# A change to a kernel

A Trainium2 kernel in Tile. Each change is traced through the code before it is run; then its result is given, and at the end why.

## The inputs

From the reference program:

~~~python
D_MODEL = 1024
BATCH = 1
SEQ = 1024
DEPTH = 2
CHUNK = 64
N_META = 16
N_PAD = CHUNK - N_META
N_MIXERS = 2
RMS_EPS = 1e-6
L2_EPS = 1e-6
GDN_QK_HEADS = 8
GDN_V_HEADS = 16
GDN_HEAD_DIM = 128
GDN_CONV = 4
GDN_KEY_DIM = GDN_QK_HEADS * GDN_HEAD_DIM
GDN_VAL_DIM = GDN_V_HEADS * GDN_HEAD_DIM
GDN_QKV_DIM = 2 * GDN_KEY_DIM + GDN_VAL_DIM
GDN_IN = GDN_QKV_DIM + GDN_VAL_DIM + 2 * GDN_V_HEADS
ML_HEADS = 4
ML_QK_DIM = 128
ML_V_DIM = 256
ML_GATE_CAP = 15.0
ML_QK_TOT = ML_HEADS * ML_QK_DIM
ML_V_TOT = ML_HEADS * ML_V_DIM
ML_IN = 2 * ML_QK_TOT + 2 * ML_V_TOT + 2 * ML_HEADS
FFN_DIM = 2816
FFN_CONV = 3
N_GDN_LAYERS = (DEPTH + 1) // 2
N_ML_LAYERS = DEPTH // 2
kernel_name = "hybrid_gdn_mlstm_convffn_trunk"
_drawn_inputs = setup_inputs
def setup_inputs(seed: int = 0) -> dict:
    key = jax.random.key(seed)
    ks = jax.random.split(key, 20)
    f32 = jnp.float32
    nrm = lambda k, shape, s: jax.random.normal(k, shape, f32) * s
    x = nrm(ks[0], (BATCH, SEQ, D_MODEL), 1.0)
    meta_tokens = nrm(ks[1], (N_META, D_MODEL), 1.0)
    norm_w = 1.0 + nrm(ks[2], (DEPTH, 4, D_MODEL), 0.05)
    gdn_w_in = nrm(ks[3], (N_GDN_LAYERS, D_MODEL, GDN_IN), D_MODEL ** -0.5)
    gdn_conv_w = nrm(ks[4], (N_GDN_LAYERS, GDN_CONV, GDN_QKV_DIM), GDN_CONV ** -0.5)
    gdn_a_log = jnp.log(jax.random.uniform(ks[5], (N_GDN_LAYERS, GDN_V_HEADS), f32, 1.0, 16.0))
    dt = jnp.exp(jax.random.uniform(ks[6], (N_GDN_LAYERS, GDN_V_HEADS), f32, np.log(1e-3), np.log(1e-1)))
    gdn_dt_bias = dt + jnp.log(-jnp.expm1(-dt))
    gdn_norm_w = 1.0 + nrm(ks[7], (N_GDN_LAYERS, GDN_HEAD_DIM), 0.05)
    gdn_w_out = nrm(ks[8], (N_GDN_LAYERS, GDN_VAL_DIM, D_MODEL), GDN_VAL_DIM ** -0.5)
    ml_w_in = nrm(ks[9], (N_ML_LAYERS, D_MODEL, ML_IN), D_MODEL ** -0.5)
    ig_b = nrm(ks[10], (N_ML_LAYERS, ML_HEADS), 0.1)
    fg_b = jnp.linspace(3.0, 6.0, ML_HEADS, dtype=f32)[None] + nrm(ks[11], (N_ML_LAYERS, ML_HEADS), 0.1)
    ml_gate_b = jnp.concatenate([ig_b, fg_b], -1)
    ml_norm_w = 1.0 + nrm(ks[12], (N_ML_LAYERS, ML_V_TOT), 0.05)
    ml_w_out = nrm(ks[13], (N_ML_LAYERS, ML_V_TOT, D_MODEL), ML_V_TOT ** -0.5)
    ffn_w_up = nrm(ks[14], (DEPTH, D_MODEL, 2 * FFN_DIM), D_MODEL ** -0.5)
    ffn_conv_w = nrm(ks[15], (DEPTH, FFN_CONV, 2 * FFN_DIM), FFN_CONV ** -0.5)
    ffn_conv_b = nrm(ks[16], (DEPTH, 2 * FFN_DIM), 0.01)
    ffn_w_down = nrm(ks[17], (DEPTH, FFN_DIM, D_MODEL), FFN_DIM ** -0.5)
    return {"x": x, "meta_tokens": meta_tokens, "norm_w": norm_w,
            "gdn_w_in": gdn_w_in, "gdn_conv_w": gdn_conv_w, "gdn_a_log": gdn_a_log,
            "gdn_dt_bias": gdn_dt_bias, "gdn_norm_w": gdn_norm_w, "gdn_w_out": gdn_w_out,
            "ml_w_in": ml_w_in, "ml_gate_b": ml_gate_b, "ml_norm_w": ml_norm_w, "ml_w_out": ml_w_out,
            "ffn_w_up": ffn_w_up, "ffn_conv_w": ffn_conv_w, "ffn_conv_b": ffn_conv_b, "ffn_w_down": ffn_w_down}
def setup_inputs(seed=0):
    import zlib
    import numpy as np
    out = dict(_drawn_inputs(seed))
    spreads = {}
    factors = {'ffn_conv_b': 4.202}
    for name, (base, spread) in spreads.items():
        noise = np.random.default_rng([zlib.crc32(name.encode()), seed]).standard_normal(out[name].shape)
        drawn = base * np.exp(spread * noise) if base else spread * noise
        out[name] = __import__('jax').numpy.asarray(drawn.astype(out[name].dtype))
    for name, factor in factors.items():
        out[name] = (out[name] * factor).astype(out[name].dtype)
    return out
~~~

## The kernel

This version passes the check below. Parts that the changes do not touch are left out, as marked.

~~~python
from itertools import islice
import numpy as np
import concourse.bass as bass
import concourse.tile as tile
from concourse import mybir
from concourse.masks import make_identity
F32 = mybir.dt.float32
F32R = mybir.dt.float32r
F16 = mybir.dt.float16
AF = mybir.ActivationFunctionType
ALU = mybir.AluOpType
PSUM = bass.MemoryType.PSUM
DRAM = bass.MemoryType.DRAM
P = 128
D = 1024
KD = D // P
SEQ = 1024
NMETA = 16
NTOK = NMETA + SEQ
BS = 348
NB = 3
TP = NB * BS
CH = 116
NC_B = BS // CH
NCH = TP // CH
NQK = 8
NV = 16
GDN_COLS = 6176
GDN_T = 48
ML_H = 4
ML_T = 24
FFN = 2816
NF = FFN // P
EPS = 1e-6
LEVELS = (2, 4, 8, 16, 32, 64)
def weave(*parts):
    live = [[g, max(n, 1), 0] for g, n in parts]
    while live:
        p = min(live, key=lambda p: (p[2] + 0.5) / p[1])
        try:
            next(p[0])
            p[2] += 1
        except StopIteration:
            live.remove(p)
def run(g):
    for _ in g:
        pass
class Trunk:
    def __init__(self, tc, a):
        self.tc, self.nc, self.a = tc, tc.nc, a
    def page(self, tag, name, bufs, dt=F32):
        return self.pool.tile([P, BS], dt, tag=tag, name=name, bufs=bufs)
    def split_weights(self, src, name, km=None, cols=P):
        nc = self.nc
        n = km[0] * km[1] if km else KD
        hi = self.pw.tile([P, KD, P], F32R, tag="whi", name=f"whi_{name}")[:, :, :cols]
        lo = self.pw.tile([P, KD, P], F32R, tag="wlo", name=f"wlo_{name}")[:, :, :cols]
        half = n // 2
        for i in range(2):
            sl = slice(i * half, (i + 1) * half)
            raw = self.pw.tile([P, KD // 2, P], F32, tag="raw", name=f"raw_{name}_{i}", bufs=2)[:, :half, :cols]
            if km:
                kh = km[0] // 2
                nc.sync.dma_start(raw.rearrange("p (k m) c -> p k m c", k=kh), src[:, i * kh : (i + 1) * kh])
            else:
                nc.sync.dma_start(raw, src[:, sl])
            nc.scalar.copy(hi[:, sl], raw)
            nc.gpsimd.tensor_tensor(lo[:, sl], raw, hi[:, sl].bitcast(F32), ALU.subtract)
        return hi, lo
    def split_act(self, src, hi, lo, lo_engine=None):
        nc = self.nc
        nc.scalar.copy(hi, src)
        (lo_engine or nc.vector).tensor_tensor(lo, src, hi.bitcast(F32), ALU.subtract)
    def mm3(self, out, w, x, k0, start, stop):
        nc = self.nc
        nc.tensor.matmul(out, w[0], x[0], start=start, stop=False)
        nc.tensor.matmul(out, w[0], x[1], start=False, stop=False)
        nc.tensor.matmul(out, w[1], x[0], start=False, stop=stop)
    def project(self, w, b, name, rows=P):
        ps = self.ps.tile([P, 512], F32, tag="pj", name=f"pj_{name}_{b}", bufs=2)
        for k in range(KD):
            self.mm3(ps[:rows, :BS], (w[0][:, k, :], w[1][:, k, :]), self.x[b][k], k, k == 0, k == KD - 1)
        return ps[:rows, :BS]
    def rstd(self, ps, scale, eps, name, tag="rs", bufs=2):
        nc = self.nc
        t = self.page(tag, f"rs_{name}", bufs)
        nc.scalar.activation(t, ps, AF.Ln, bias=self.const(eps), scale=scale)
        nc.scalar.activation(t, t, AF.Exp, scale=-0.5)
        return t
    def const(self, v):
        return self.consts[v]
    def scratch(self, name):
        return self.page("ast", name, 3)
    def feature_sum(self, pages, name):
        nc = self.nc
        ps = self.ps.tile([P, 512], F32, tag="sp", name=f"fs_{name}", bufs=2)
        for m in range(0, len(pages), 2):
            sq = [self.scratch(f"sq_{name}_{m + i}") for i in range(2)]
            for i in range(2):
                nc.scalar.activation(sq[i], pages[m + i], AF.Square)
            nc.gpsimd.tensor_tensor(sq[0], sq[0], sq[1], ALU.add)
            nc.tensor.matmul(ps[:, :BS], self.ones, sq[0], start=m == 0, stop=m + 2 == len(pages))
        return ps[:, :BS]
    def pre_norm(self, hs, b, row, name):
        nc = self.nc
        out = []
        for m in range(KD):
            hi = self.page("A", f"xh_{name}_{b}_{m}", 48, F32R)
            lo = self.page("A", f"xl_{name}_{b}_{m}", 48, F32R)
            w = self.nw[:, row, m : m + 1]
            nc.scalar.activation(hi, hs[m], AF.Copy, scale=w)
            nc.vector.scalar_tensor_tensor(lo, hs[m], w, hi.bitcast(F32), ALU.mult, ALU.subtract)
            out.append((hi, lo))
        return out, self.rstd(self.feature_sum(hs, f"{name}{b}"), 1.0 / D, EPS, f"{name}{b}", "rx", 3)
    def boundary(self, mix, b, post, pre, name):
        nc = self.nc
        hs = []
        for m in range(KD):
            h = self.fp.tile([P, BS], F32, tag="hs", name=f"hs_{name}_{b}_{m}", bufs=KD)
            nc.sync.dma_start(h, self.hs_src[b][m])
            hs.append(h)
        r = self.rstd(self.feature_sum(mix, f"o{name}{b}"), 1.0 / D, EPS, f"o{name}{b}")
        last = pre is None
        new_src = []
        for m in range(KD):
            nc.vector.scalar_tensor_tensor(mix[m], mix[m], self.nw[:, post, m : m + 1], r, ALU.mult, ALU.mult)
            (nc.vector if m % 2 else nc.gpsimd).tensor_tensor(hs[m], hs[m], mix[m], ALU.add)
            if last:
                t0 = max(NMETA - b * BS, 0)
                t1 = min(NTOK - b * BS, BS)
                o0 = b * BS + t0 - NMETA
                nc.sync.dma_start(self.a["out"][m * P : (m + 1) * P, o0 : o0 + t1 - t0], hs[m][:, t0:t1])
            else:
                d = self.pd.tile([P, BS], F32, tag=f"hs_{name}_{b}_{m}", name=f"hsd_{name}_{b}_{m}", bufs=1)
                nc.sync.dma_start(d, hs[m])
                new_src.append(d)
        if last:
            return None
        self.new_src.append(new_src)
        return self.pre_norm(hs, b, pre, name)
    def out_group(self, g, ks, last, w, inputs, acc, name, post, pre, tag):
        nc = self.nc
        n = len(ks)
        def slab(mp):
            t = self.split_weights(
                w[ks[0] : ks[0] + n, :, 2 * mp : 2 * mp + 2, :].rearrange("k p m c -> p k m c"), f"{name}{g}_{mp}", (n, 2)
            )
            return t
        def unit(b, m, t):
            ps = self.ps.tile([P, 512], F32, tag="pj", name=f"op_{name}_{g}_{b}_{m}", bufs=2)
            for i, k in enumerate(ks):
                self.mm3(ps[:, :BS], (t[0][:, 2 * i + m % 2, :], t[1][:, 2 * i + m % 2, :]), inputs(k, b), i, i == 0, i == n - 1)
            if g == 0:
                acc[b][m] = self.page(tag, f"acc_{name}_{b}_{m}", self.bufs[tag])
                nc.vector.tensor_copy(acc[b][m], ps[:, :BS])
            else:
                with self.tc.high_priority(3000 if last else 0):
                    nc.vector.tensor_tensor(acc[b][m], acc[b][m], ps[:, :BS], ALU.add)
        slabs = [slab(mp) for mp in range(KD // 2)]
        if last:
            self.new_src, nxt = [], []
            ins = nc.scalar.preload_act_table_set("natural_log_exp_and_others")
            self.order(ins, self.last_act)
        for b in range(NB):
            for m in range(KD):
                unit(b, m, slabs[m // 2])
                yield
            if last:
                nxt.append(self.boundary(acc[b], b, post, pre, name))
        if last:
            self.hs_src = self.new_src
            self.x, self.r = zip(*nxt) if pre is not None else (None, None)
    def gate_rows(self, w, b, name):
        row = self.core.tile([P, BS], F32, tag="e", name=f"grow_{name}_{b}", bufs=3)[:32]
        self.nc.vector.tensor_tensor(row, self.project(w, b, f"g{name}", rows=32), self.r[b][:32], ALU.mult)
        return row
    def gates_columns(self, rows, name):
        nc = self.nc
        cols = self.core.tile([CH, BS], F32, tag="att", name=f"gcol_{name}", bufs=4)[:, : NCH * 32]
        pt = self.ps.tile([P, 512], F32, tag="sp", name=f"gt_{name}", bufs=2)
        for c in range(NCH):
            row = rows[c // NC_B][:, c % NC_B * CH : (c % NC_B + 1) * CH]
            nc.tensor.transpose(pt[:CH, c * 32 : (c + 1) * 32], row, self.ident[:32, :32])
        nc.vector.tensor_copy(cols, pt[:CH, : NCH * 32])
        return cols.rearrange("p (c g) -> p c g", g=32)
    def pair(self, n, name, tag="att"):
        t = self.core.tile([CH, BS], F32, tag=tag, name=name, bufs=4)
        return t[:, :n], t[:, n : 2 * n]
    def log1p_exp_neg_abs(self, x, u, z, z2, p):
        nc = self.nc
        nc.scalar.activation(u, x, AF.Abs)
        nc.scalar.activation(u, u, AF.Exp, scale=-1.0)
        nc.vector.tensor_scalar(z, u, 2.0, None, ALU.add)
        nc.vector.reciprocal(z, z)
# ... lines 195 to 202 left out
    def decay_tables(self, g, li, n, name):
        nc = self.nc
        w = n * NCH
        mk = lambda s, p=CH: self.tp.tile([p, n, NCH], F32, tag=f"dt_{s}", name=f"dt_{s}_{name}", bufs=1)
        f = lambda t: t.rearrange("p h c -> p (h c)")
        pg = self.ps.tile([P, 512], F32, tag="sp", name=f"cum_{name}", bufs=2)
        nc.tensor.matmul(pg[:CH, :w], self.tri, g, start=True, stop=True)
        G, s1, nE, kt, gt = mk("G"), mk("s1"), mk("nE"), mk("kt"), mk("gt", P)
        nc.vector.tensor_copy(f(G), pg[:CH, :w])
        pl = self.ps.tile([P, 512], F32, tag="sp", name=f"tot_{name}", bufs=2)
        nc.tensor.matmul(pl[:, :w], self.ones[:CH, :], g, start=True, stop=True)
        nc.scalar.activation(f(gt), pl[:, :w], AF.Exp)
        nc.vector.tensor_tensor(f(s1), li, f(G), ALU.subtract)
        nc.vector.tensor_tensor(f(kt), pl[:CH, :w], f(s1), ALU.add)
        nc.scalar.activation(f(kt), f(kt), AF.Exp)
# ... lines 218 to 220 left out
    def decay_block(self, tb, li, h, b, name, rows_bias=None):
        nc = self.nc
        pr = self.ps.tile([P, 512], F32, tag="sp", name=f"row_{name}", bufs=2)
# ... lines 224 to 226 left out
        eG = self.core.tile([P, BS], F32, tag="e", name=f"eG_{name}", bufs=3)
        nc.scalar.activation(eG, pr[:, :BS], AF.Exp)
        E = self.core.tile([CH, BS], F32, tag="e", name=f"E_{name}", bufs=3)
        for c in range(NC_B):
            cc = b * NC_B + c
            sl = slice(c * CH, (c + 1) * CH)
            nc.vector.tensor_scalar(E[:, sl], pr[:CH, sl], tb["s1"][:, h, cc : cc + 1], li[:, h, cc : cc + 1], ALU.add, ALU.min)
        nc.scalar.activation(E, E, AF.Exp)
        return E, eG
    def score_block(self, lhs, rhs, mask, name):
        nc = self.nc
        ps = self.ps.tile([P, 512], F32, tag="sp", name=f"sc_{name}", bufs=2)
        for c in range(NC_B):
            sl = slice(c * CH, (c + 1) * CH)
            nc.tensor.matmul(ps[:CH, sl], lhs[:, sl], rhs[:, sl], start=True, stop=True)
        out = self.core.tile([CH, BS], F32, tag=f"sc_{name[:2]}", name=f"scs_{name}", bufs=1)
        v = lambda t: t.rearrange("p (c i) -> p c i", c=NC_B)
        nc.vector.tensor_tensor(v(out), v(ps[:CH, :BS]), mask.unsqueeze(1).broadcast_to([CH, NC_B, CH]), ALU.mult)
        return out
    def gdn_gates(self, rows):
        nc = self.nc
        cols = self.gates_columns(rows, "gdn")
        w = NV * NCH
        hc = lambda t: t.rearrange("p (h c) -> p h c", c=NCH)
        swap = lambda lo: cols[:, :, lo : lo + NV].rearrange("p c h -> p h c")
        bx, ax = self.pair(w, "gd_x")
        u, z = self.pair(w, "gd_u")
        z2, p = self.pair(w, "gd_p")
        g, _ = self.pair(w, "gd_g", "qd")
        lb = self.tp.tile([CH, NV, NCH], F32, tag="lb", name="gd_lb", bufs=1)
        nc.vector.tensor_copy(hc(bx), swap(0))
        nc.vector.tensor_tensor(hc(ax), swap(NV), self.dtb.unsqueeze(2).broadcast_to([CH, NV, NCH]), ALU.add)
        self.log1p_exp_neg_abs(bx, u, z, z2, p)
        lbf = lb.rearrange("p h c -> p (h c)")
        nc.vector.scalar_tensor_tensor(lbf, bx, 0.0, p, ALU.min, ALU.subtract)
        self.log1p_exp_neg_abs(ax, u, z, z2, p)
        nc.vector.scalar_tensor_tensor(g, ax, 0.0, p, ALU.max, ALU.add)
        nc.vector.tensor_tensor(hc(g), hc(g), self.nea.unsqueeze(2).broadcast_to([CH, NV, NCH]), ALU.mult)
        return lb, self.decay_tables(g, lbf, NV, "gdn")
    def gdn(self):
        a = self.a
        self.o_src = {}
        self.pages_of = {}
        self.blocks = {}
        n_all = NQK * NB
        tiles = lambda h: [h, NQK + h, 2 * NQK + 2 * h, 2 * NQK + 2 * h + 1, 32 + 2 * h, 32 + 2 * h + 1]
        def project(n):
            h, part = divmod(n, NB)
            if part < 2:
                if h + 1 < NQK:
                    t = tiles(h + 1)
                    yield from self.gdn_project(h + 1, t[2 * part : 2 * part + 2], 2 * part)
                    if part == 1:
                        self.burst([y for i in range(4) for y in self.pages_of[h + 1, i]], self.last, AF.Silu)
            elif h + 1 < NQK:
                yield from self.gdn_project(h + 1, tiles(h + 1)[4:], 4)
                self.burst([y for i in (4, 5) for y in self.pages_of[h + 1, i]], self.last, AF.Silu)
        wg = self.split_weights(a["gdn_gate_w"], "gdn_gates", None, 32)
        t0 = tiles(0)
        ws = [self.split_weights(a["gdn_w_in"][t], f"gi{t}") for t in t0[:3]]
        rows = []
        for b in range(NB):
            rows.append(self.gate_rows(wg, b, "gdn"))
            for i in range(3):
                self.gdn_unit(0, i, t0[i], ws[i], b)
        lb, tb = self.gdn_gates(rows)
        run(self.gdn_project(0, t0[3:4], 3))
        self.burst([y for i in range(4) for y in self.pages_of[0, i]], self.last, AF.Silu)
        def first():
            yield from self.gdn_project(0, tiles(0)[4:], 4)
            self.burst([y for i in (4, 5) for y in self.pages_of[0, i]], self.last, AF.Silu)
        weave((self.gdn_prepare(0, tb, lb), 13), (first(), 6))
        out = self.gdn_out([0, 1, 2])
        for n in range(n_all):
            parts = [(self.gdn_recur(n, tb), 15)]
            if n + 1 < n_all:
                parts.insert(0, (self.gdn_prepare(n + 1, tb, lb), 13))
            if n:
                parts.append((self.gdn_finish(n - 1), 2))
            parts.append((project(n), 6) if n < n_all - NB else (islice(out, 16), 16))
            weave(*parts)
        weave((self.gdn_finish(n_all - 1), 2), (out, 24))
    def conv(self, pool, ps, y, taps, bias, key, b, name, bufs):
        nc = self.nc
        K = taps.shape[1]
        u = pool.tile([P, K - 1 + BS], F32, tag="u", name=f"u_{name}", bufs=bufs)
        nc.vector.tensor_tensor(u[:, K - 1 :], ps, self.r[b], ALU.mult)
        old = self.tails.pop(key, None)
        if old is None:
            nc.gpsimd.memset(u[:, : K - 1], 0.0)
        else:
            nc.gpsimd.tensor_copy(u[:, : K - 1], old)
        if b < NB - 1:
            tail = pool.tile([P, K - 1], F32, tag="tail", name=f"tail_{name}", bufs=6)
            nc.gpsimd.tensor_copy(tail, u[:, BS:])
            self.tails[key] = tail
        nc.scalar.activation(y, u[:, K - 1 :], AF.Identity, scale=taps[:, K - 1 : K], bias=0.0 if bias is None else bias)
        for j in range(K - 2, -1, -1):
            ins = nc.vector.scalar_tensor_tensor(y, u[:, j : j + BS], taps[:, j : j + 1], y, ALU.mult, ALU.add)
        return ins
    def gdn_unit(self, h, i, t, w, b):
        nc = self.nc
        ps = self.project(w, b, f"gi{t}")
        y = self.page("C", f"gy_{t}_{b}", self.c_pages)
        self.pages_of.setdefault((h, i), []).append(y)
        if i >= 4:
            self.last = nc.vector.tensor_tensor(y, ps, self.r[b], ALU.mult)
        else:
            self.last = self.conv(self.core, ps, y, self.cw[:, t, :], None, t, b, f"g{t}_{b}", 2)
    def gdn_project(self, h, tiles, i0):
        for i, t in enumerate(tiles):
            w = self.split_weights(self.a["gdn_w_in"][t], f"gi{t}")
            for b in range(NB):
                self.gdn_unit(h, i0 + i, t, w, b)
                yield
    def burst(self, pages, after, func):
        tc, nc = self.tc, self.nc
        with tc.high_priority(100000):
            prev = after
            for y in pages:
                ins = nc.scalar.activation(y, y, func)
                self.order(ins, prev)
                prev = ins
            self.last_act = nc.scalar.preload_act_table_set("natural_log_exp_and_others")
            self.order(self.last_act, prev)
    def order(self, later, earlier):
        self.tc.add_manual_dep(
            later.ins,
            earlier.ins.name,
            mybir.DependencyInfo(mybir.DependencyClass.NoSync, mybir.DependencyReason.DATA),
            reason="issue order",
        )
    def gdn_prepare(self, n, tb, lb):
        nc, core = self.nc, self.core
        h, b = divmod(n, NB)
        q, k = self.pages_of[h, 0][b], self.pages_of[h, 1][b]
        nm = f"{h}_{b}"
        ksq = self.scratch(f"ksq_{nm}")
        nc.scalar.activation(ksq, k, AF.Square)
        ps = self.ps.tile([P, 512], F32, tag="sp", name=f"kn_{nm}", bufs=2)
        nc.tensor.matmul(ps[:, :BS], self.ones, ksq, start=True, stop=True)
        rk = self.rstd(ps[:, :BS], 1.0, EPS, f"k{nm}")
        nc.vector.tensor_tensor(k, k, rk, ALU.mult)
        yield
        kk = self.score_block(k, k, self.m_strict, f"kk{nm}")
        yield
        qk = self.score_block(k, q, self.m_incl, f"qk{nm}")
        yield
        at, qd, invs = [], [], []
        XT = [None, None]
        for i in range(2):
            vh = 2 * h + i
            E, eG = self.decay_block(tb, lb, vh, b, f"{vh}_{b}")
            invs.append(self.inverse(kk, E, f"{vh}_{b}", i, XT))
            next(invs[i])
            att = core.tile([CH, BS], F32, tag="att", name=f"att_{vh}_{b}", bufs=4)
            nc.gpsimd.tensor_tensor(att, qk, E, ALU.mult)
            at.append(att)
            qe = core.tile([P, BS], F32, tag="qd", name=f"qd_{vh}_{b}", bufs=4)
            nc.gpsimd.tensor_tensor(qe, q, eG, ALU.mult)
            qd.append(qe)
            yield
        while invs:
            for g in list(invs):
                if next(g, 1):
                    invs.remove(g)
            yield
        self.blocks[n] = (at, qd, XT)
    def gdn_recur(self, n, tb):
        nc, core = self.nc, self.core
        h, b = divmod(n, NB)
        q, k, v0, v1 = [self.pages_of[h, i][b] for i in range(4)]
        at, qd, XT = self.blocks[n]
        nm = f"{h}_{b}"
# ... lines 401 to 403 left out
        def turn(c):
            cc = b * NC_B + c
            sl = slice(c * CH, (c + 1) * CH)
            kts[c] = core.tile([CH, 2, P], F32, tag="ktb", name=f"ktb_{nm}_{c}", bufs=2)
            vts[c] = core.tile([CH, 2, P], F32, tag="vt", name=f"vt_{nm}_{c}", bufs=2)
            pt = self.ps.tile([P, 512], F32, tag="sp", name=f"tr_{nm}_{c}", bufs=2)
            for i, t in enumerate((k, v0, v1)):
                nc.tensor.transpose(pt[:CH, i * P : (i + 1) * P], t[:, sl], self.ident)
            nc.scalar.copy(vts[c], pt[:CH, P : 3 * P].rearrange("p (i d) -> p i d", i=2))
            nc.vector.tensor_tensor(
                kts[c],
                pt[:CH, :P].unsqueeze(1).broadcast_to([CH, 2, P]),
                tb["kt"][:, 2 * h : 2 * h + 2, cc : cc + 1].broadcast_to([CH, 2, P]),
                ALU.mult,
            )
        o = core.tile([P, 2, BS], F32, tag="o", name=f"o_{nm}", bufs=2)
        def outputs(c, S, wv):
            sl = slice(c * CH, (c + 1) * CH)
            po = self.ps.tile([P, 512], F32, tag="sp", name=f"oc_{nm}_{c}", bufs=2)
            for i in range(2):
                os = po[:, i * CH : (i + 1) * CH]
                if S is not None:
                    nc.tensor.matmul(os, S[:, i, :], qd[i][:, sl], start=True, stop=False)
                nc.tensor.matmul(os, wv[:, i, :], at[i][:, sl], start=S is None, stop=True)
            nc.scalar.copy(o[:, :, sl], po[:, : 2 * CH].rearrange("p (i t) -> p i t", i=2))
        waiting = None
        turn(0); turn(1)
        yield
        for c in range(NC_B):
            S = self.S
            cc = b * NC_B + c
            sl = slice(c * CH, (c + 1) * CH)
            cn = f"{nm}_{c}"
            if S is None:
                r = [vts[c][:, i, :] for i in range(2)]
            else:
                ps = self.ps.tile([P, 512], F32, tag="sp", name=f"ks_{cn}", bufs=2)
                nc.tensor.matmul(ps[:CH, : 2 * P], k[:, sl], S.rearrange("p i d -> p (i d)"), start=True, stop=True)
                r = []
                for i in range(2):
                    rt = core.tile([CH, P], F32, tag=f"r{i}", name=f"r{i}_{cn}", bufs=1)
                    nc.vector.scalar_tensor_tensor(
                        rt, ps[:CH, i * P : (i + 1) * P], tb["nE"][:, 2 * h + i, cc : cc + 1], vts[c][:, i, :], ALU.mult, ALU.add
                    )
                    r.append(rt)
                yield
            pw = self.ps.tile([P, 512], F32, tag="sp", name=f"w_{cn}", bufs=2)
            for i in range(2):
                nc.tensor.matmul(pw[:CH, i * P : (i + 1) * P], XT[i][:, sl], r[i], start=True, stop=True)
            wv = core.tile([CH, 2, P], F32, tag="wv", name=f"wv_{cn}", bufs=2)
            nc.vector.tensor_copy(wv.rearrange("p i d -> p (i d)"), pw[:CH, : 2 * P])
            if c + 2 < NC_B:
                turn(c + 2)
            yield
            if cc < NCH - 1:
                pn = self.ps.tile([P, 512], F32, tag="sp", name=f"S_{cn}", bufs=2)
                for i in range(2):
                    nc.tensor.matmul(pn[:, i * P : (i + 1) * P], kts[c][:, i, :], wv[:, i, :], start=True, stop=True)
                Sn = core.tile([P, 2, P], F32, tag="S", name=f"St_{cn}", bufs=2)
                if S is None:
                    nc.vector.tensor_copy(Sn.rearrange("p i d -> p (i d)"), pn[:, : 2 * P])
                else:
                    for i in range(2):
                        nc.vector.scalar_tensor_tensor(
                            Sn[:, i, :], S[:, i, :], tb["gt"][:, 2 * h + i, cc : cc + 1], pn[:, i * P : (i + 1) * P], ALU.mult, ALU.add
                        )
                self.S = Sn
# ... lines 471 to 477 left out
        qsq = core.tile([P, BS], F32, tag="qsq", name=f"qsq_{nm}", bufs=1)
        nc.scalar.activation(qsq, q, AF.Square, scale=float(np.sqrt(P * EPS * P)))
        self.blocks[n] = (o, qsq)
    def gdn_finish(self, n):
        h, b = divmod(n, NB)
        o, qsq = self.blocks.pop(n)
        for i in range(2):
            vh = 2 * h + i
            z = self.pages_of[h, 4 + i][b]
            self.finish_head([o[:, i, :]], [z], [self.gnw], qsq, vh, b, 1.28e-10, f"{vh}_{b}")
            yield
    def finish_head(self, os, zs, ws, extra, k0, b, eps, name):
# ... lines 490 to 492 left out
        for i, o in enumerate(os):
            sq = self.scratch(f"osq_{name}_{i}")
            nc.scalar.activation(sq, o, AF.Square)
            if acc is not None:
                nc.gpsimd.tensor_tensor(sq, sq, acc, ALU.add)
            acc = sq
        ps = self.ps.tile([P, 512], F32, tag="sp", name=f"on_{name}", bufs=2)
        nc.tensor.matmul(ps[:, :BS], self.ones, acc, start=True, stop=True)
        r = self.rstd(ps[:, :BS], 1.0 / (n * P), eps, f"on{name}")
        for i, o in enumerate(os):
# ... lines 503 to 505 left out
            d = self.pd.tile([P, BS], F32, tag=f"o_{self.sub}_{k0 + i}_{b}", name=f"od_{self.sub}_{k0 + i}_{b}", bufs=1)
            nc.sync.dma_start(d, y)
            self.o_src[k0 + i, b] = d
    def inverse(self, kk, E, name, par, out):
# ... lines 510 to 512 left out
        half = lambda tag, n, dt=F16: core.tile([CH, NC_B, CH], dt, tag=tag, name=f"{tag}_{name}", bufs=n)
# ... lines 514 to 516 left out
        A = core.tile([CH, BS], F32, tag="e", name=f"A_{name}", bufs=3)
# ... lines 518 to 520 left out
        I, Ib = self.i16, self.i16.unsqueeze(1).broadcast_to([CH, NC_B, CH])
        X, Z = half("X", 2), half("Z", 2)
        bank = lambda tag, n: self.ps.tile([P, 512], F32, tag=tag, name=f"{tag}_{name}_{n}", bufs=2)[:CH]
# ... lines 524 to 573 left out
        R = half("l0", 2)
# ... lines 575 to 580 left out
        XT = core.tile([CH, BS], F32, tag="XT", name=f"XT_{name}", bufs=4)
        nc.scalar.copy(XT, pf[:, :BS])
        out[par] = XT
    def ml_gates(self, rows):
# ... lines 585 to 588 left out
        li = self.tp.tile([CH, ML_H, NCH], F32, tag="li", name="mg_li", bufs=1)
# ... lines 590 to 592 left out
        p, _ = self.pair(w, "mg_p")
        for t, lo in ((lif, 0), (lf, ML_H)):
# ... lines 595 to 601 left out
    def mlstm(self):
        a = self.a
        self.o_src = {}
        self.pages_of = {}
        self.blocks = {}
        tiles = lambda h: [h, ML_H + h, 8 + 2 * h, 9 + 2 * h, 16 + 2 * h, 17 + 2 * h]
        def project(n):
            h, part = divmod(n, NB)
            if h + 1 < ML_H:
                yield from self.ml_project(h + 1, tiles(h + 1)[2 * part : 2 * part + 2], 2 * part)
                if part == 2:
                    self.burst([y for i in (4, 5) for y in self.pages_of[h + 1, i]], self.last, AF.Sigmoid)
        def first():
            yield from self.ml_project(0, t0[4:], 4)
            self.burst([y for i in (4, 5) for y in self.pages_of[0, i]], self.last, AF.Sigmoid)
        wg = self.split_weights(a["ml_gate_w"], "ml_gates", None, 32)
        t0 = tiles(0)
        ws = [self.split_weights(a["ml_w_in"][t], f"mi{t}") for t in t0[:3]]
        rows = []
        for b in range(NB):
            rows.append(self.gate_rows(wg, b, "ml"))
            for i in range(3):
                self.ml_unit(0, i, t0[i], ws[i], b)
        li, tb = self.ml_gates(rows)
        run(self.ml_project(0, t0[3:4], 3))
        n_all = ML_H * NB
        weave((self.ml_prepare(0, tb, li), 4), (first(), 6))
        out = self.ml_out([0])
        for n in range(n_all):
            parts = [(self.ml_recur(n, tb), 9), (project(n), 6) if n < n_all - NB else (islice(out, 8), 8)]
            if n + 1 < n_all:
                parts.insert(0, (self.ml_prepare(n + 1, tb, li), 4))
            if n:
                parts.append((self.ml_finish(n - 1), 1))
            weave(*parts)
        weave((self.ml_finish(n_all - 1), 1), (out, 1))
    def ml_unit(self, h, i, t, w, b):
        nc = self.nc
        ps = self.project(w, b, f"mi{t}")
        y = self.page("C", f"my_{t}_{b}", self.c_pages)
        self.pages_of.setdefault((h, i), []).append(y)
        if i == 0:
            self.last = nc.vector.scalar_tensor_tensor(y, ps, float(P) ** -0.5, self.r[b], ALU.mult, ALU.mult)
        else:
            self.last = nc.vector.tensor_tensor(y, ps, self.r[b], ALU.mult)
    def ml_project(self, h, tiles, i0):
        for i, t in enumerate(tiles):
            w = self.split_weights(self.a["ml_w_in"][t], f"mi{t}")
            for b in range(NB):
                self.ml_unit(h, i0 + i, t, w, b)
                yield
    def ml_prepare(self, n, tb, li):
        nc, core = self.nc, self.core
        h, b = divmod(n, NB)
        q, k = self.pages_of[h, 0][b], self.pages_of[h, 1][b]
        nm = f"{h}_{b}"
        qk = self.score_block(k, q, self.m_incl, f"mq{nm}")
        yield
        E, eG = self.decay_block(tb, li, h, b, f"m{nm}")
        at = core.tile([CH, BS], F32, tag="att", name=f"matt_{nm}", bufs=4)
        nc.gpsimd.tensor_tensor(at, qk, E, ALU.mult)
        qd = core.tile([P, BS], F32, tag="qd", name=f"mqd_{nm}", bufs=4)
        nc.gpsimd.tensor_tensor(qd, q, eG, ALU.mult)
        yield
        self.blocks[n] = (at, qd)
    def ml_recur(self, n, tb):
        nc, core = self.nc, self.core
        h, b = divmod(n, NB)
        k, v0, v1 = [self.pages_of[h, i][b] for i in (1, 2, 3)]
        at, qd = self.blocks[n]
        nm = f"{h}_{b}"
        if b == 0:
            self.S = None
        ktb = core.tile([CH, NC_B, P], F32, tag="ktb", name=f"mktb_{nm}", bufs=2)
        vt = core.tile([CH, NC_B, 3, P], F32, tag="vt", name=f"mvt_{nm}", bufs=2)
        nc.gpsimd.memset(vt[:, :, 2, :], 1.0)
        for c in range(NC_B):
            cc = b * NC_B + c
            sl = slice(c * CH, (c + 1) * CH)
            pt = self.ps.tile([P, 512], F32, tag="px", name=f"mtr_{nm}_{c}", bufs=2)
            for i, t in enumerate((k, v0, v1)):
                nc.tensor.transpose(pt[:CH, i * P : (i + 1) * P], t[:, sl], self.ident)
            nc.scalar.copy(vt[:, c, :2, :], pt[:CH, P : 3 * P].rearrange("p (i d) -> p i d", i=2))
            nc.vector.tensor_scalar(ktb[:, c, :], pt[:CH, :P], tb["kt"][:, h, cc : cc + 1], None, ALU.mult)
            yield
        o = core.tile([P, 3, BS], F32, tag="o", name=f"mo_{nm}", bufs=2)
        fl = lambda t: t.rearrange("p i d -> p (i d)")
        for c in range(NC_B):
            S = self.S
# ... lines 691 to 693 left out
            po = self.ps.tile([P, 512], F32, tag="pp", name=f"moc_{cn}", bufs=2)
# ... lines 695 to 701 left out
            if cc < NCH - 1:
                pn = self.ps.tile([P, 512], F32, tag="pp", name=f"mS_{cn}", bufs=2)
                nc.tensor.matmul(pn[:, : 3 * P], ktb[:, c, :], fl(vt[:, c, :, :]), start=True, stop=True)
                Sn = core.tile([P, 3, P], F32, tag="S", name=f"mSt_{cn}", bufs=2)
# ... lines 706 to 726 left out
    def gdn_out(self, groups):
        return self.mixer_out(groups, NV, self.a["gdn_w_out"], "go", 1, 2)
    def ml_out(self, groups):
        return self.mixer_out(groups, 2 * ML_H, self.a["ml_w_out"], "mo", 5, 6)
    def mixer_out(self, groups, nk, w_out, name, post, pre):
        nc = self.nc
        if groups[0] == 0:
# ... lines 734 to 746 left out
    def ffn(self, L, post, pre):
# ... lines 748 to 750 left out
        def unit(j, half, w, b):
            t = half * NF + j
            ps = self.project(w, b, f"fu{L}_{t}")
            y = self.fp.tile([P, BS], F32, tag="fy", name=f"fy_{L}_{t}_{b}", bufs=5)
# ... lines 755 to 764 left out
        weights = lambda j, half: self.split_weights(a["ffn_w_up"][L, half * NF + j], f"fu{L}_{half * NF + j}")
# ... lines 766 to 784 left out
    def ffn_constants(self, L):
        self.fcw = self.fp.tile([P, 2 * NF, 3], F32, name=f"fcw_{L}")
        self.fcb = self.fp.tile([P, 2 * NF], F32, name=f"fcb_{L}")
        self.nc.sync.dma_start(self.fcw, self.a["ffn_conv_w"][:, L])
        self.nc.sync.dma_start(self.fcb, self.a["ffn_conv_b"][:, L])
    def page_m(self, name, dt=F32):
        return self.fp.tile([P, BS], dt, tag="M", name=name, bufs=25)
    def run(self, ctx):
        tc, nc, a = self.tc, self.nc, self.a
        self.c_pages = 24
        self.bufs = dict(A=48, C=self.c_pages)
        self.pool = ctx.enter_context(tc.tile_pool(name="pages", bufs=1))
        self.pw = ctx.enter_context(tc.tile_pool(name="weights", bufs=4))
        self.pc = ctx.enter_context(tc.tile_pool(name="constants", bufs=1))
        self.pd = ctx.enter_context(tc.tile_pool(name="spill", bufs=1, space=DRAM))
        self.ps = ctx.enter_context(tc.tile_pool(name="psum", bufs=1, space=PSUM))
        pc = self.pc
        ld = lambda n, shape, dt=F32: self._load(n, shape, dt)
        self.ident = pc.tile([P, P], F32, name="ident")
        make_identity(nc, self.ident)
        self.ones = pc.tile([P, P], F32, name="ones")
        nc.vector.memset(self.ones, 1.0)
        self.i16 = pc.tile([CH, CH], F16, name="i16")
        nc.vector.tensor_copy(self.i16, self.ident[:CH, :CH])
        self.tri = ld("tri", [CH, CH])
        self.m_incl = ld("tri", [CH, CH], name="m_incl") if False else self.tri
        self.m_strict = ld("m_strict", [CH, CH])
        self.m0 = ld("m0", [CH, CH], F16)
        mw = a["mlev"].shape[1]
        ml = ld("mlev", [CH, mw], F16)
        self.mlev, o = [], 0
        for s in LEVELS:
            n = {2: 58, 4: 56, 8: 56, 16: 64, 32: 64, 64: 64}[s]
            self.mlev.append(ml[:, o : o + n])
            o += n
        self.nw = ld("norm_w", [P, 8, KD])
# ... lines 821 to 828 left out
        self.consts = {}
        vals = (EPS, 1.28e-10)
        ct = pc.tile([P, len(vals)], F32, name="cvals")
        for i, v in enumerate(vals):
            nc.vector.memset(ct[:, i : i + 1], v)
            self.consts[v] = ct[:, i : i + 1]
        self.hs_src = [[a["hs0"][b, m] for m in range(KD)] for b in range(NB)]
        def phase(name, bufs=1):
            return tc.tile_pool(name=name, bufs=bufs, reuse_waits="tile")
        first = []
        self.tails = {}
        for b in range(NB):
            hs = []
            for m in range(KD):
                h = self.page("C", f"hs_in_{b}_{m}", self.c_pages)
                nc.sync.dma_start(h, self.hs_src[b][m])
                hs.append(h)
            first.append(self.pre_norm(hs, b, 0, "in"))
        self.x, self.r = zip(*first)
        with phase("gdn_tables") as self.tp, phase("gdn_core") as self.core:
            self.plev = []
            for s in LEVELS:
                t = self.core.tile([CH, NC_B, CH], F16, tag=f"pl{s}", name=f"pl{s}", bufs=1)
                nc.gpsimd.memset(t, 0.0)
                self.plev.append(t)
            self.sub = "g"
            self.gdn()
        with phase("ffn0") as self.fp:
            self.ffn_constants(0)
            run(self.gdn_out([3]))
            self.ffn(0, 3, 4)
        with phase("ml_tables") as self.tp, phase("ml_core") as self.core:
            self.sub = "m"
            self.mlstm()
        with phase("ffn1") as self.fp:
            self.ffn_constants(1)
            run(self.ml_out([1]))
            self.ffn(1, 7, None)
    def _load(self, n, shape, dt=F32, name=None):
        t = self.pc.tile(shape, dt, name=name or f"c_{n}")
        self.nc.sync.dma_start(t, self.a[n])
        return t
def constants():
# ... lines 872 to 877 left out
    }
    parts = []
    for s in LEVELS:
        rows = np.arange(CH)[:, None]
        n = {2: 58, 4: 56, 8: 56, 16: 64, 32: 64, 64: 64}[s]
        cols = np.arange(CH + 64)
        cols = cols[(cols // s) % 2 == 0][:n][None, :]
        parts.append(((rows // (2 * s) == cols // (2 * s)) & ((rows // s) % 2 == 1)).astype(np.float16))
    c["mlev"] = np.concatenate(parts, 1)
    return c
def arrange(x, meta_tokens, norm_w, gdn_w_in, gdn_conv_w, gdn_a_log, gdn_dt_bias, gdn_norm_w, gdn_w_out, ml_w_in, ml_gate_b, ml_norm_w, ml_w_out, ffn_w_up, ffn_conv_w, ffn_conv_b, ffn_w_down):
    f = lambda t: np.ascontiguousarray(t)
    hs = np.concatenate([meta_tokens, x[0], np.zeros((TP - NTOK, D), x.dtype)], 0)
# ... lines 891 to 893 left out
    rows = lambda w: f(w.reshape(-1, P, KD, P))
# ... lines 895 to 914 left out
def build(nc, arrays):
    from contextlib import ExitStack
    a = {}
    for n, v in arrays.items():
        a[n] = nc.dram_tensor(f"in_{n}_dram", v.shape, mybir.dt.from_np(v.dtype), kind="ExternalInput").ap()
    a["out"] = nc.dram_tensor("out_0_dram", (D, SEQ), F32, kind="ExternalOutput").ap()
    with tile.TileContext(nc) as tc, ExitStack() as ctx:
        Trunk(tc, a).run(ctx)
def kernel(**inputs):
    import concourse.bacc as bacc
    from concourse.bass_utils import run_bass_kernel_spmd
    nc = bacc.Bacc("TRN2", target_bir_lowering=False, num_devices=1)
    arrays = arrange(**{n: np.asarray(v) for n, v in inputs.items()})
    build(nc, arrays)
    r = run_bass_kernel_spmd(nc, [{f"in_{n}_dram": v for n, v in arrays.items()}], core_ids=[0])
    out = r.results[0]["out_0_dram"]
    return np.ascontiguousarray(out.T)[None]
~~~

## The check

Each version is built for the chip and then run in the instruction-level simulator with its race detector on. The run must end, and the outputs must be finite and agree with the reference within bounds. A version can fail by a data race, a semaphore race, a deadlock, NaN or inf, wrong values, a read of memory that it has not written, or a refusal by the build. The simulator fills memory that was never written with NaN and refuses most reads of bytes that still belong to an earlier tile. Tile gives a tile its slot at its first write; tiles of one tag take their slots in the order in which the code first writes them, while other ready work may be reordered; a deadlock over slots is found when the kernel is built.

## Change 1, to the kernel above

~~~diff
--- before.py
+++ after.py
@@ -101,17 +101,30 @@
             nc.gpsimd.tensor_tensor(sq[0], sq[0], sq[1], ALU.add)
             nc.tensor.matmul(ps[:, :BS], self.ones, sq[0], start=m == 0, stop=m + 2 == len(pages))
         return ps[:, :BS]
-    def pre_norm(self, hs, b, row, name):
-        nc = self.nc
+    def pre_norm(self, hs, b, row, name, late):
+        nc = self.nc
+        r = None if late else self.rstd(self.feature_sum(hs, f"{name}{b}"), 1.0 / D, EPS, f"{name}{b}")
         out = []
         for m in range(KD):
             hi = self.page("A", f"xh_{name}_{b}_{m}", 48, F32R)
             lo = self.page("A", f"xl_{name}_{b}_{m}", 48, F32R)
             w = self.nw[:, row, m : m + 1]
-            nc.scalar.activation(hi, hs[m], AF.Copy, scale=w)
-            nc.vector.scalar_tensor_tensor(lo, hs[m], w, hi.bitcast(F32), ALU.mult, ALU.subtract)
+            if late:
+                nc.scalar.activation(hi, hs[m], AF.Copy, scale=w)
+                nc.vector.scalar_tensor_tensor(lo, hs[m], w, hi.bitcast(F32), ALU.mult, ALU.subtract)
+            else:
+                y = self.scratch(f"xs_{name}_{b}_{m}")
+                nc.vector.scalar_tensor_tensor(y, hs[m], w, r, ALU.mult, ALU.mult)
+                self.split_act(y, hi, lo, nc.gpsimd if m % 3 == 2 else nc.vector)
             out.append((hi, lo))
-        return out, self.rstd(self.feature_sum(hs, f"{name}{b}"), 1.0 / D, EPS, f"{name}{b}", "rx", 3)
+        if late:
+            r = self.rstd(self.feature_sum(hs, f"{name}{b}"), 1.0 / D, EPS, f"{name}{b}", "rx", 3)
+        return out, r
+    def take(self, out, ps, b):
+        r = self.r[b]
+        if r is None:
+            return self.nc.scalar.copy(out, ps)
+        return self.nc.vector.tensor_tensor(out, ps, r[: out.shape[0]], ALU.mult)
     def boundary(self, mix, b, post, pre, name):
         nc = self.nc
         hs = []
@@ -137,7 +150,7 @@
         if last:
             return None
         self.new_src.append(new_src)
-        return self.pre_norm(hs, b, pre, name)
+        return self.pre_norm(hs, b, pre, name, True)
     def out_group(self, g, ks, last, w, inputs, acc, name, post, pre, tag):
         nc = self.nc
         n = len(ks)
@@ -172,7 +185,7 @@
             self.x, self.r = zip(*nxt) if pre is not None else (None, None)
     def gate_rows(self, w, b, name):
         row = self.core.tile([P, BS], F32, tag="e", name=f"grow_{name}_{b}", bufs=3)[:32]
-        self.nc.vector.tensor_tensor(row, self.project(w, b, f"g{name}", rows=32), self.r[b][:32], ALU.mult)
+        self.take(row, self.project(w, b, f"g{name}", rows=32), b)
         return row
     def gates_columns(self, rows, name):
         nc = self.nc
@@ -310,7 +323,7 @@
         nc = self.nc
         K = taps.shape[1]
         u = pool.tile([P, K - 1 + BS], F32, tag="u", name=f"u_{name}", bufs=bufs)
-        nc.vector.tensor_tensor(u[:, K - 1 :], ps, self.r[b], ALU.mult)
+        self.take(u[:, K - 1 :], ps, b)
         old = self.tails.pop(key, None)
         if old is None:
             nc.gpsimd.memset(u[:, : K - 1], 0.0)
@@ -320,7 +333,7 @@
             tail = pool.tile([P, K - 1], F32, tag="tail", name=f"tail_{name}", bufs=6)
             nc.gpsimd.tensor_copy(tail, u[:, BS:])
             self.tails[key] = tail
-        nc.scalar.activation(y, u[:, K - 1 :], AF.Identity, scale=taps[:, K - 1 : K], bias=0.0 if bias is None else bias)
+        nc.scalar.activation(y, ps if self.r[b] is None else u[:, K - 1 :], AF.Identity, scale=taps[:, K - 1 : K], bias=0.0 if bias is None else bias)
         for j in range(K - 2, -1, -1):
             ins = nc.vector.scalar_tensor_tensor(y, u[:, j : j + BS], taps[:, j : j + 1], y, ALU.mult, ALU.add)
         return ins
@@ -330,7 +343,7 @@
         y = self.page("C", f"gy_{t}_{b}", self.c_pages)
         self.pages_of.setdefault((h, i), []).append(y)
         if i >= 4:
-            self.last = nc.vector.tensor_tensor(y, ps, self.r[b], ALU.mult)
+            self.last = self.take(y, ps, b)
         else:
             self.last = self.conv(self.core, ps, y, self.cw[:, t, :], None, t, b, f"g{t}_{b}", 2)
     def gdn_project(self, h, tiles, i0):
@@ -427,7 +440,7 @@
                 nc.tensor.matmul(os, wv[:, i, :], at[i][:, sl], start=S is None, stop=True)
             nc.scalar.copy(o[:, :, sl], po[:, : 2 * CH].rearrange("p (i t) -> p i t", i=2))
         waiting = None
-        turn(0); turn(1)
+        turn(0)
         yield
         for c in range(NC_B):
             S = self.S
@@ -452,8 +465,8 @@
                 nc.tensor.matmul(pw[:CH, i * P : (i + 1) * P], XT[i][:, sl], r[i], start=True, stop=True)
             wv = core.tile([CH, 2, P], F32, tag="wv", name=f"wv_{cn}", bufs=2)
             nc.vector.tensor_copy(wv.rearrange("p i d -> p (i d)"), pw[:CH, : 2 * P])
-            if c + 2 < NC_B:
-                turn(c + 2)
+            if c + 1 < NC_B:
+                turn(c + 1)
             yield
             if cc < NCH - 1:
                 pn = self.ps.tile([P, 512], F32, tag="sp", name=f"S_{cn}", bufs=2)
@@ -643,7 +656,7 @@
         if i == 0:
             self.last = nc.vector.scalar_tensor_tensor(y, ps, float(P) ** -0.5, self.r[b], ALU.mult, ALU.mult)
         else:
-            self.last = nc.vector.tensor_tensor(y, ps, self.r[b], ALU.mult)
+            self.last = self.take(y, ps, b)
     def ml_project(self, h, tiles, i0):
         for i, t in enumerate(tiles):
             w = self.split_weights(self.a["ml_w_in"][t], f"mi{t}")
@@ -843,7 +856,7 @@
                 h = self.page("C", f"hs_in_{b}_{m}", self.c_pages)
                 nc.sync.dma_start(h, self.hs_src[b][m])
                 hs.append(h)
-            first.append(self.pre_norm(hs, b, 0, "in"))
+            first.append(self.pre_norm(hs, b, 0, "in", False))
         self.x, self.r = zip(*first)
         with phase("gdn_tables") as self.tp, phase("gdn_core") as self.core:
             self.plev = []
~~~

### Trace

1. Hunks in order.
   - `pre_norm` gains `late`. With `late` false it makes `r` with `rstd` on its default tag ("rs", bufs 2), scales into an "ast" page `y`, and splits with `split_act`. With `late` true it keeps tag "rx", bufs 3.
   - `take(out, ps, b)` is new: a ScalarE copy if `self.r[b]` is None, else a VectorE multiply.
   - `boundary` passes True.
   - `gate_rows`, `conv`, `gdn_unit` (i >= 4) and `ml_unit` (i > 0) go through `take`.
   - The first activation of `conv` picks `ps` or `u`.
   - `gdn_recur` calls `turn(0)` ahead of the loop, then `turn(c + 1)` in the body.
   - `Trunk.run` passes False.

2. Trips of `gdn_recur`. Before: `turn(0); turn(1)`, then `turn(2)` in trip 0. After: `turn(0)`, then `turn(1)` in trip 0, `turn(2)` in trip 1, and nothing in trip 2, because 3 < NC_B = 348/116 = 3 is false. Each of the indices 0, 1, 2 is filled before its use. "ktb" and "vt" have two slots. `turn(2)` takes the slots of chunk 0, whose readers are the w matmul (S None), the `rt` computation and the pn matmul of trip 0. All of these are coded before `turn(2)` in trip 1 and do not depend on it. The declarations of `kts`, `vts` and the tail of the trip are in left-out lines; the printed uses stay in order. This place closes.

3. "sp" banks in the same hunk: `turn(1)` takes its bank after `pw`, whose reader is `nc.vector.tensor_copy(wv...)`, already coded. `pt` is read by `nc.scalar.copy(vts[c]...)` and the `kts` multiply, and these need only "vt"/"ktb" slots that are free by step 2. Nothing holds a bank here.

4. Operands of the new path. `y` is [128, 348] F32 in SBUF, with `hs[m]` and `r` in SBUF and `w` a [128, 1] scalar. `split_act` writes `hi` on ScalarE, then `lo` on VectorE or, for m = 2 and 5, on GpSimd. Every operand of that GpSimd subtract (`y`, `hi.bitcast(F32)`, `lo`) is in SBUF, so the rule in the Trainium skill's page "PSUM — Partial Sum Buffer" that GpSimd cannot touch PSUM is kept. In `take`, `r[: out.shape[0]]` is 32 rows for `gate_rows` and 128 elsewhere, which matches `ps`. The shapes are sound.

5. "ast" pages, bufs 3. `feature_sum` takes pairs 0/1, 2/3, 4/5, 6/7; then eight `y` pages follow in code order. Each `y` is released by its copy and subtract, which write "A" pages. "A" counts 3 x 8 x 2 = 48 of 48, so the first batch waits on none. Could the `y` pages hold up the sums? They come after the sums of their own block, and their readers are immediate. No cycle on "ast" alone.

6. What does `pre_norm(..., False)` return? `r = None if late else self.rstd(...)` gives a real tile when `late` is false; `if late:` is skipped; `return out, r` hands that tile on. Then `self.x, self.r = zip(*first)` makes `self.r` three real tiles, none of them None. Hence during `gdn()` the branch `if r is None` in `take` is never entered, and `conv` reads `u`, not `ps`.

7. First consequence, in arithmetic: x already carries `r` through `scalar_tensor_tensor(y, hs[m], w, r, ALU.mult, ALU.mult)`, and `take` multiplies the projection by the same `r` again. With inputs of unit variance over 1024 features, `r` is near 1 with a spread of about 2%, so v, the gates and z would carry an extra factor of that size. Whether this exceeds the bounds is not printed; whether it is reached at all depends on step 8.

8. Second consequence, in slots. The three tiles are `rs_in0`, `rs_in1`, `rs_in2`, all tag "rs" with bufs 2. The former code used "rx" with 3, one slot per block. A slot comes back after every accessor of its tile has run.
   - `rs_in0` takes slot 0, `rs_in1` slot 1.
   - `rs_in2` needs `rs_in0` or `rs_in1` to be finished with.
   - Readers of `rs_in0`: the eight `y` multiplies of block 0, `gate_rows` for b = 0, and `gdn_unit(h, i, t, w, 0)` for every h = 0..7 and i = 0..5.
   - `rs_in1` has the same list for b = 1.

9. Can those readers all run before `rs_in2` exists? Each but the `y` multiplies reads a "pj" bank (bufs 2) filled by `project`. The order of first writes on "pj" is: gates b=0, three units b=0, gates b=1, three units b=1, gates b=2, three units b=2, then `run(self.gdn_project(0, t0[3:4], 3))`, beginning with b=0 again. The bank of gates b=2 is first written by a matmul reading `self.x[2][0]`. That `hi` page is written from `y` = `xs_in_2_0`, which reads `rs_in2`. So the bank for tile 3, b=0, which is later on the same tag, cannot come before it. Its reader `take(u[:, K - 1 :], ps, 0)` reads `rs_in0`.

10. The chain closes on itself: `rs_in2` waits for the release of `rs_in0` or `rs_in1`; `rs_in0` waits for unit (0, 3, b=0), `rs_in1` for unit (0, 3, b=1); both wait on the "pj" order behind gates b=2; gates b=2 waits for x[2]; x[2] waits for `rs_in2`. Does any reordering escape? Priority moves ready work, but it does not change the order of first writes within a tag, and the x[2] dependence is on data. The unprinted lines add no slot to "rs", since `page(tag, name, bufs)` is called with 2.

11. Remaining places. `boundary` with True goes through "rx", 3 slots for 3 blocks. Those of the mlstm and ffn phases rotate as before, and `take` with a non-None `r` equals the old multiply. `self.last` is returned as an instruction by both branches. These are unchanged in effect.

12. Weighing: the slot cycle is met on every schedule, while the kernel is built. The doubled scale of step 7 would only show if the program ran. The forecast is a deadlock over the two "rs" slots, found by the build.

Verdict before the run: it deadlocks (chance of passing: 3 in 100).

### Result

The version deadlocked.

~~~text
DeadlockException: Deadlock detected!
Tile raw_gi32_0_1047 (needed by I-1048, InstDMACopy from kernel.py::66) is waiting for a slot of tag 'raw' of pool 'weights' (bufs=2); all of that tag's slots are held by raw_gi17_0_913, raw_gi17_1_917.
Tile whi_gi17_911 (needed by I-915, InstTensorCopy from kernel.py::67) is waiting for a slot of tag 'whi' of pool 'weights' (bufs=4); all of that tag's slots are held by whi_gdn_gates_399, whi_gi0_409, whi_gi16_429, whi_gi8_419.
Tile rs_in2_330 (needed by I-331, InstActivation from kernel.py::87) is waiting for a slot of tag 'rs' of pool 'pages' (bufs=2); all of that tag's slots are held by rs_in0_146, rs_in1_238.
If the tiles on a line above must be live at the same time, raise bufs= for their tag or give some of them another tag.
  line 941, in kernel: build(nc, arrays)
  line 934, in build: with tile.TileContext(nc) as tc, ExitStack() as ctx:
~~~

## Trying a fix

Steps 6 and 8 to 10 found it: rs_in2_330 waits while rs_in0_146 and rs_in1_238 hold both 'rs' slots. `return out, r` exports the early scale; the None that `take` and `conv` expect must be returned. A third slot would leave step 7's double scaling.

~~~diff
--- before.py
+++ after.py
@@ -120,5 +120,5 @@
         if late:
             r = self.rstd(self.feature_sum(hs, f"{name}{b}"), 1.0 / D, EPS, f"{name}{b}", "rx", 3)
-        return out, r
+        return out, r if late else None
     def take(self, out, ps, b):
         r = self.r[b]
~~~

Each early scale now ends with its eight `y` multiplies, so block 2 gets a slot without any projection, and the second factor of step 7 goes. The None branches run for the first time: two ScalarE reads of one "pj" bank in `conv`, and a ScalarE copy as `self.last` ahead of a burst. Neither adds a slot or a byte. A left-out line of the first phase that reads `self.r` would break, which is unlikely; a pass is expected. Chance of passing: 89 in 100.

The patched version passed the check.

The pass confirms that ending the early scale at its eight multiplies breaks the cycle, and that the `None` branches agree with the reference within bounds. The patch cures the fault for the check and gives up no part of the change; the patched version was not run on a chip. The `turn` order passed only together with the rest. In `ml_unit`, the `i == 0` line has no `None` branch, though its `self.r[b]` is real there.

## Why change 1 failed

The rule, stated in step 8 and borne out by the message, is that a slot returns only when the accessors of its tile are done. What protected these lines before the change was `"rx", 3`: one slot per block, so a scale could stay live through the units of all eight heads without holding up the next block's scale.

On a chip. The build stops while the instructions are being ordered, so no program exists and nothing reaches a chip.

The trace in hindsight. The forecast was right, and by the real cause. Steps 6 and 8 decided it: `return out, r` keeps three long-lived tiles on a tag with two slots. Step 9 closed the cycle through the order of first writes on "pj". Beside "rs" the message names `whi` and `raw`; the "pj" route follows from the stated rule but is not shown in the message.

The build's result settles the doubt in step 10 about escaping by reordering. Step 7's doubled `r` follows from the code but was never run; the patched version lacks it, because `self.r` is None there. Step 2's order of `turn` calls rested partly on left-out lines. The patched version keeps that order and passes, so the run supports the step, though no run tested that hunk alone.

To carry over. When a change moves a tile from a tag sized for its whole lifetime to a smaller default tag, check whether the tile is still returned and read later; count the tiles live together against `bufs` before the next first write.
